# A change to a kernel

A Trainium2 kernel in Tile. Each change is traced through the code before it is run; then its result is given, and at the end why.

## The inputs

From the reference program:

~~~python
D_MODEL = 1024
BATCH = 1
SEQ = 1024
DEPTH = 1
GRID_W = 64
CTX_LEN = 256
N_MIXERS = 2
N_MOD = 6
NORM_EPS = 1e-6
NA_HEADS = 16
NA_HEAD_DIM = D_MODEL // NA_HEADS
NA_WIN_H = 8
NA_WIN_W = 16
HY_FILTER_WIDTH = 64
HY_EMB_DIM = 33
HY_BANDS = (HY_EMB_DIM - 1) // 2
HY_SHORT_WIDTH = 3
HY_DECAY_TARGET = 1e-2
HY_SHORT_DECAY_PCT = 0.3
HY_LONG_DECAY_PCT = 1.5
D_FF = 2816
FFN_CONV_WIDTH = 3
kernel_name = 'hybrid_na_hyena_diffusion_block'
~~~

The reference program's inputs, by name, type and shape:

~~~text
x: float32 [1, 1024, 1024]
c: float32 [1, 1024]
ctx: float32 [1, 256, 1024]
c_ctx: float32 [1024]
l0_w_mod: float32 [1024, 6144]
l0_b_mod: float32 [6144]
l0_norm1: float32 [1024]
l0_norm2: float32 [1024]
l0_na_w_qkv: float32 [1024, 3072]
l0_na_q_gain: float32 [64]
l0_na_k_gain: float32 [64]
l0_na_rpb: float32 [16, 15, 31]
l0_na_w_o: float32 [1024, 1024]
l0_ffn_w_up: float32 [1024, 5632]
l0_ffn_conv_w: float32 [3, 2816]
l0_ffn_conv_b: float32 [2816]
l0_ffn_w_down: float32 [2816, 1024]
l1_w_mod: float32 [1024, 6144]
l1_b_mod: float32 [6144]
l1_norm1: float32 [1024]
l1_norm2: float32 [1024]
l1_hy_w_in: float32 [1024, 3072]
l1_hy_b_in: float32 [3072]
l1_hy_short_w: float32 [3, 3072]
l1_hy_short_b: float32 [3072]
l1_hy_f_w1: float32 [33, 64]
l1_hy_f_b1: float32 [64]
l1_hy_f_w2: float32 [64, 64]
l1_hy_f_b2: float32 [64]
l1_hy_f_w3: float32 [64, 64]
l1_hy_f_b3: float32 [64]
l1_hy_f_wout: float32 [64, 2048]
l1_hy_f_freq: float32 [64]
l1_hy_d_bias: float32 [1024]
l1_hy_w_out: float32 [1024, 1024]
l1_hy_b_out: float32 [1024]
l1_ffn_w_up: float32 [1024, 5632]
l1_ffn_conv_w: float32 [3, 2816]
l1_ffn_conv_b: float32 [2816]
l1_ffn_w_down: float32 [2816, 1024]
~~~

## The kernel

This version passes the check below.

~~~python
from contextlib import ExitStack
import numpy as np
import concourse.bass as bass
import concourse.tile as tile
from concourse import mybir
from concourse.masks import make_identity
from concourse._compat import with_exitstack
F32 = mybir.dt.float32
F32R = mybir.dt.float32r
AF = mybir.ActivationFunctionType
ALU = mybir.AluOpType
AX = mybir.AxisListType
PSUM = bass.MemoryType.PSUM
DRAM = bass.MemoryType.DRAM
P = 128
D = 1024
KC = D // P
SEQ = 1024
CTX = 256
ROWS, COLS = 16, 64
NB = 8
WH, WW = 8, 16
HEADS = 16
DH = 64
NPAIR = HEADS // 2
DFF = 2816
NF = DFF // P
EPS = 1e-6
SCALE = DH ** -0.5
NT = NB + CTX // P
TORD = [NB, NB + 1] + list(range(NB))
BIG = 1e30
HALF = 512
MW = 256
AHEAD = 1
WB = 21
FT = -1
WS = 512
TP = [0, 1, 4, 5, 2, 6, 3, 7]
LORD = [0, 1, 4, 5, 2, 3, 6, 7]
GROUPS = [2, 3, 3, 3]
LA, LB = 3, 2
DA, DB = (2, 1, 7), (2, 1, 7)
UA = 6
EV, LD, NLD = 4, (0,), 4
WL = (1, 3, 5, 7)
NA = ()
WD, SQD = range(8), ()
LAG = 1
DG = (1,)
HP_ = (3, 5, 6)
RL = 6
WORD = (1, 2, 5, 6, 7, 3, 4)
DORD = (2, 1, 5, 6, 3, 7, 4)
@with_exitstack
def block_kernel(ctx, tc, x, ctxt, cc, w_mod, b_col, b_row, n1, n2, w_qkv, gains, rpb_t, mask_i, mask_r, w_o,
                 w_up, conv_w, conv_b, w_down, comb, out):
    nc = tc.nc
    PE, ACT, DVE, POOL, SP = nc.tensor, nc.scalar, nc.vector, nc.gpsimd, nc.sync
    def pool(name, bufs=1, space=None, side=None):
        kw = {}
        if space is not None:
            kw["space"] = space
        if side is not None:
            kw["side"] = side
        if space is not DRAM:
            kw["reuse_waits"] = "tile"
        return tc.tile_pool(name=name, bufs=bufs, **kw)
    def f(ap):
        return ap.bitcast(F32)
    xv = x.rearrange("(r b j) d -> b r j d", r=ROWS, b=NB, j=8)
    ov = out.rearrange("(r b j) d -> b r j d", r=ROWS, b=NB, j=8)
    const = ctx.enter_context(pool("const"))
    dram = ctx.enter_context(pool("dram", space=DRAM))
    ident = const.tile([P, P], F32, name="ident")
    make_identity(nc, ident)
    ones = const.tile([P, 1], F32, name="ones")
    POOL.memset(ones, 1.0)
    mhalf = const.tile([P, 4], F32, name="mhalf")
    POOL.memset(mhalf, -0.5)
    cc_sb = const.tile([P, KC, 2], F32, name="cc_sb")
    SP.dma_start(out=cc_sb, in_=cc)
    cs = const.tile([P, KC, 2], F32, name="cs")
    ACT.activation(cs, cc_sb, AF.Exp, scale=-1.0)
    DVE.tensor_scalar(cs, cs, 1.0, None, ALU.add)
    DVE.reciprocal(cs, cs)
    DVE.tensor_tensor(cs, cs, cc_sb, ALU.mult)
    c4 = const.tile([P, KC, 2, 2], F32R, name="c4")
    DVE.tensor_copy(c4[:, :, 0, :], cs)
    DVE.tensor_tensor(c4[:, :, 1, :], cs, f(c4[:, :, 0, :]), ALU.subtract)
    s1 = const.tile([P, KC, 2], F32, name="s1")
    b1 = const.tile([P, KC, 2], F32, name="b1")
    s2 = const.tile([P, KC], F32, name="s2")
    b2 = const.tile([P, KC], F32, name="b2")
    o_dram = dram.tile([NPAIR, P, SEQ], F32, name="o_dram")
    g_dram = dram.tile([2, D], F32, name="g_dram")
    x1_dram = dram.tile([NB, P, D], F32, name="x1_dram")
    act_dram = dram.tile([NF // 2, P, 7, HALF], F32, name="act_dram")
    big = ctx.enter_context(pool("big", side="right"))
    SLOTS = dict(gb=1, t4=2, wa=6, wx=2, r4=1, rh=4, rl=4)
    def slot(tag, name, dt=F32R, shape=(P, D)):
        return big.tile(list(shape), dt, tag=tag, bufs=SLOTS[tag], name=name)
    order = ["gb", "t4", "t4"] + ["wa"] * 6 + ["wx"] * 2 + ["r4"] + ["rh"] * 4 + ["rl"] * 4
    hth, htl = {}, {}
    for i, t in enumerate(TORD):
        hth[t] = slot(order[2 * i], f"hth{t}", shape=(P, KC, P))
        htl[t] = slot(order[2 * i + 1], f"htl{t}", shape=(P, KC, P))
    wm = w_mod.rearrange("(k p) n -> p k n", p=P)
    wpool = ExitStack()
    wsb = wpool.enter_context(pool("wsb", side="right"))
    pstack = ctx.enter_context(ExitStack())
    ps = pstack.enter_context(pool("ps", space=PSUM))
    wq = {}
    wraw = {}
    def fetch_w(p, k):
        wraw[p, k] = wsb.tile([P, 3 * P], F32, tag="w", bufs=WB, name=f"wraw{p}_{k}")
        SP.dma_start(out=wraw[p, k], in_=w_qkv[p, k])
    def prep_w(p, k, raw=None):
        if raw is None:
            raw = wraw.pop((p, k))
        wh = wsb.tile([P, 3 * P], F32R, tag="w", bufs=WB, name=f"wh{p}_{k}")
        wl = wsb.tile([P, 3 * P], F32R, tag="w", bufs=WB, name=f"wl{p}_{k}")
        if p == 0 and k in WD:
            DVE.tensor_copy(wh, raw)
        else:
            ACT.activation(wh, raw, AF.Copy)
        (DVE if p and k in WL else POOL).tensor_tensor(wl, raw, f(wh), ALU.subtract)
        wq[p, k] = (wh, wl)
    def norm_rows(t, sq, ss, sqd=False):
        if sqd:
            DVE.tensor_tensor_reduce(out=sq, in0=t, in1=t, scale=1.0, scalar=0.0, op0=ALU.mult, op1=ALU.add,
                                     accum_out=ss)
        else:
            ACT.activation(sq, t, AF.Square, accum_out=ss)
        DVE.tensor_scalar(ss, ss, 1.0 / D, EPS, ALU.mult, ALU.add)
        POOL.tensor_tensor(ss, ss, mhalf[:, 0:1], ALU.pow)
    att = ExitStack()
    sa = att.enter_context(pool("sa"))
    xin = {}
    def load_x(t):
        xt = sa.tile([P, D], F32, tag="pt", bufs=4, name=f"xt{t}")
        if t < NB:
            SP.dma_start(out=xt, in_=xv[t])
        else:
            SP.dma_start(out=xt, in_=ctxt[(t - NB) * P:(t - NB + 1) * P, :])
        xin[t] = xt
    def stats_x(t):
        ss = const.tile([P, 1], F32, tag="ss", bufs=3, name=f"ss{t}")
        norm_rows(xin[t], htl[t].rearrange("p a b -> p (a b)"), ss, t in SQD)
        DVE.tensor_scalar(xin[t], xin[t], ss, None, ALU.mult)
    def transpose_x(t):
        for g in range(2):
            pt = ps.tile([P, 4, P], F32, tag="tr", bufs=3, name=f"pt{t}_{g}")
            for k in range(4):
                PE.transpose(pt[:, k, :], xin[t][:, (4 * g + k) * P:(4 * g + k + 1) * P], ident)
            v = sa.tile([P, 4, P], F32, tag="p", bufs=4, name=f"hv{t}_{g}")
            j = 0 if t < NB else 1
            for k in range(4):
                kk = 4 * g + k
                sc, sh = s1[:, kk, j:j + 1], b1[:, kk, j:j + 1]
                if kk < EV:
                    DVE.tensor_scalar(v[:, k, :], pt[:, k, :], sc, sh, ALU.mult, ALU.add)
                else:
                    ACT.activation(v[:, k, :], pt[:, k, :], AF.Identity, bias=sh, scale=sc)
            hh = hth[t][:, 4 * g:4 * g + 4, :]
            ACT.activation(hh, v, AF.Copy)
            (DVE if g in LD or t in TORD[:NLD] else POOL).tensor_tensor(htl[t][:, 4 * g:4 * g + 4, :], v, f(hh), ALU.subtract)
    with pool("sm") as sm:
        segs = [1024, 1536, 0, 512]
        MB, PTM = 8, (8, 9, 10)
        AH = MB + len(PTM)
        mraw = {}
        def load_m(i):
            si, k2 = divmod(i, 4)
            if i in PTM:
                mraw[i] = sa.tile([P, 2, HALF], F32, tag="pt", bufs=4, name=f"mraw{i}")
            else:
                mraw[i] = sm.tile([P, 2, HALF], F32, tag="mraw", bufs=MB, name=f"mraw{i}")
            SP.dma_start(out=mraw[i], in_=wm[:, 2 * k2:2 * k2 + 2, segs[si]:segs[si] + HALF])
        def load_w(i):
            raw = sm.tile([P, 2, 3 * P], F32, tag="mraw", bufs=MB, name=f"wr0_{i}")
            SP.dma_start(out=raw, in_=w_qkv[0, 2 * i:2 * i + 2].rearrange("k p n -> p k n"))
            for k in range(2):
                prep_w(0, 2 * i + k, raw[:, k, :])
        for i in range(MB):
            load_m(i)
        load_x(TORD[0])
        for i in range(MB, AH):
            load_m(i)
        comb_sb = const.tile([4, 2], F32, name="comb_sb")
        SP.dma_start(out=comb_sb, in_=comb)
        bcol = const.tile([P, 48], F32, name="bcol")
        SP.dma_start(out=bcol, in_=b_col)
        n1c = const.tile([P, KC], F32, name="n1c")
        SP.dma_start(out=n1c, in_=n1)
        n2c = const.tile([P, KC], F32, name="n2c")
        SP.dma_start(out=n2c, in_=n2)
        gain_sb = const.tile([P, 2], F32, name="gain_sb")
        SP.dma_start(out=gain_sb, in_=gains)
        cw = const.tile([P, NF, 3], F32, name="cw")
        SP.dma_start(out=cw, in_=conv_w)
        cb = const.tile([P, NF], F32, name="cb")
        SP.dma_start(out=cb, in_=conv_b)
        qg = const.tile([P, 1], F32, name="qg")
        DVE.tensor_scalar(qg, gain_sb[:, 0:1], -SCALE, None, ALU.mult)
        kg = gain_sb[:, 1:2]
        pc = ps.tile([P, 2, KC, 2], F32, tag="po", bufs=1, name="pc")
        for si in range(4):
            pm = ps.tile([4, HALF], F32, tag="pq", bufs=2, name=f"pm{si}")
            for k2 in range(4):
                i = 4 * si + k2
                mh = sm.tile([P, 2, HALF], F32R, tag="mh", bufs=2, name=f"mh{i}")
                ml = sm.tile([P, 2, HALF], F32R, tag="ml", bufs=2, name=f"ml{i}")
                ACT.activation(mh, mraw[i], AF.Copy)
                DVE.tensor_tensor(ml, mraw[i], f(mh), ALU.subtract)
                if i + AH < 16:
                    load_m(i + AH)
                if 16 <= i + AH < 20:
                    load_w(i + AH - 16)
                if i in PTM:
                    load_x(TORD[1 + i - PTM[0]])
                for k in range(2):
                    kk = 2 * k2 + k
                    lw = c4[:, kk, :, :].rearrange("p a b -> p (a b)")
                    PE.matmul(pm, lw, mh[:, k, :], start=(kk == 0), stop=False)
                    PE.matmul(pm, lw, ml[:, k, :], start=False, stop=(kk == KC - 1))
                if i in (13, 14):
                    stats_x(TORD[i - 13])
            row = sm.tile([4, HALF], F32, tag="mrow", bufs=1, name=f"mrow{si}")
            ACT.activation(row, pm, AF.Copy)
            for k in range(4):
                PE.matmul(pc[:, si // 2, 4 * (si % 2) + k, :], row[:, k * P:(k + 1) * P], comb_sb, start=True,
                          stop=True)
            if si == 1:
                DVE.tensor_tensor(s1, pc[:, 0], bcol[:, 8:16].unsqueeze(2).broadcast_to([P, KC, 2]), ALU.add)
                DVE.scalar_tensor_tensor(s1, s1, 1.0, n1c.unsqueeze(2).broadcast_to([P, KC, 2]), ALU.add, ALU.mult)
            if si == 3:
                DVE.tensor_tensor(b1, pc[:, 1], bcol[:, 0:8].unsqueeze(2).broadcast_to([P, KC, 2]), ALU.add)
    sb = att.enter_context(pool("att"))
    mi = sb.tile([P, 3 * P], F32, name="mi")
    SP.dma_start(out=mi, in_=mask_i)
    mr = sb.tile([P, ROWS], F32, name="mr")
    SP.dma_start(out=mr, in_=mask_r)
    bias = sb.tile([P, 5, 2 * P], F32, name="bias")
    POOL.memset(bias[:, 0, :], 0.0)
    pth, ptl = [], []
    def make_pt():
        for i in range(2):
            for l in (pth, ptl):
                l.append(sa.tile([P, 6, 2, P], F32R, tag="pt", bufs=4, name=f"pt{i}_{len(ptl)}"))
                POOL.memset(f(l[i][:, 0, 1, :]), 0.0)
                POOL.memset(f(l[i][:, 3, 0, :]), 0.0)
    qd, kst, vt = {}, {}, {}
    kn = {}
    kdone = set()
    def qkv_gen(p):
        late = []
        for t in TORD:
            c0 = 0 if t < NB else P
            pq = ps.tile([P, 3 * P], F32, tag="pq", bufs=2, name=f"pq{p}_{t}")
            for k in range(KC):
                wh, wl = wq[p, k]
                PE.matmul(pq[:, c0:], hth[t][:, k, :], wh[:, c0:], start=(k == 0), stop=False)
                yield 1
                PE.matmul(pq[:, c0:], hth[t][:, k, :], wl[:, c0:], start=False, stop=False)
                yield 1
                PE.matmul(pq[:, c0:], htl[t][:, k, :], wh[:, c0:], start=False, stop=(k == KC - 1))
                if p + 1 == NPAIR and k == 0 and t in (2, 3, 4, 5):
                    wo_prep(t - 2)
                if t == TORD[FT] and k == 0 and p + 1 < NPAIR:
                    for j in range(WB - 16):
                        fetch_w(p + 1, j)
                if t == TORD[-1] and p + 1 < NPAIR:
                    prep_w(p + 1, k)
                    if k + WB - 16 < KC:
                        fetch_w(p + 1, k + WB - 16)
                yield 1
                if k == 3 and late:
                    for x in k_stack(p, late.pop()):
                        yield x
            n = (2 * P - c0) // DH
            sq = sb.tile([P, 4, DH], F32, tag="qsq", bufs=1, name=f"qsq{p}_{t}")
            ss = sb.tile([P, 4], F32, tag="qss", bufs=3, name=f"qss{p}_{t}")
            ACT.activation(sq[:, 4 - n:, :], pq[:, c0:2 * P].rearrange("p (h d) -> p h d", d=DH), AF.Square)
            DVE.tensor_reduce(ss[:, 4 - n:], sq[:, 4 - n:, :], axis=AX.X, op=ALU.add)
            DVE.tensor_scalar(ss[:, 4 - n:], ss[:, 4 - n:], 1.0 / DH, EPS, ALU.mult, ALU.add)
            POOL.tensor_tensor(ss[:, 4 - n:], ss[:, 4 - n:], mhalf[:, 4 - n:], ALU.pow)
            for h in range(2):
                v = sb.tile([P, 2, DH], F32R, tag="v", bufs=23, name=f"v{p}_{h}_{t}")
                pv = pq[:, 2 * P + h * DH:2 * P + (h + 1) * DH]
                ACT.activation(v[:, 0, :], pv, AF.Copy)
                DVE.tensor_tensor(v[:, 1, :], pv, f(v[:, 0, :]), ALU.subtract)
                vt[p, h, t] = v
                if t < NB:
                    q = sb.tile([P, 2, DH], F32, tag="q", bufs=14, name=f"q{p}_{h}_{t}")
                    DVE.tensor_tensor(q, pq[:, h * DH:(h + 1) * DH].unsqueeze(1).broadcast_to([P, 2, DH]),
                                      ss[:, h:h + 1].unsqueeze(2).broadcast_to([P, 2, DH]), ALU.mult)
                    qd[p, h, t] = q
            g, i = t // 2, t % 2
            if i == 0:
                kn[p, g] = sb.tile([P, 2, P], F32, tag="kn", bufs=2, name=f"kn{p}_{g}")
            DVE.tensor_tensor(kn[p, g][:, i, :].rearrange("p (h d) -> p h d", d=DH),
                              pq[:, P:2 * P].rearrange("p (h d) -> p h d", d=DH),
                              ss[:, 2:4].unsqueeze(2).broadcast_to([P, 2, DH]), ALU.mult)
            if t == TORD[0]:
                for h in range(2):
                    kst[p, h] = sb.tile([P, NT * P], F32R, tag="k", bufs=4, name=f"k{p}_{h}")
            if i == 1:
                late.append(g)
        for x in k_stack(p, late.pop()):
            yield x
    def k_stack(p, g):
        pt = ps.tile([P, 2, P], F32, tag="tr", bufs=3, name=f"kt{p}_{g}")
        for m in range(2):
            PE.transpose(pt[:, m, :], kn[p, g][:, m, :], ident)
        yield 2
        kdone.add((p, g))
        for h in range(2):
            a, b = h * DH, (h + 1) * DH
            o = DH - a
            ks = kst[p, h][:, g * 2 * P:(g + 1) * 2 * P].rearrange("p (m n) -> p m n", n=P)
            ACT.activation(ks[a:b], pt[a:b], AF.Copy, scale=kg[a:b])
            DVE.scalar_tensor_tensor(ks[o:o + DH], pt[a:b], kg[a:b], f(ks[a:b]), ALU.mult, ALU.subtract)
    def build_bias(hd):
        rt = sb.tile([P, 3, P], F32, tag="rpb", bufs=1, name=f"rpb{hd}")
        SP.dma_start(out=rt, in_=rpb_t[hd])
        m4 = mr.unsqueeze(2).broadcast_to([P, ROWS, 8])
        def part(i, j0):
            for j in range(2):
                POOL.tensor_tensor(bias[:, i, j * P:(j + 1) * P].rearrange("p (r c) -> p r c", c=8), m4,
                                   rt[:, j0 + j, :].rearrange("p (r c) -> p r c", c=8), ALU.subtract)
        part(3, 1)
        POOL.tensor_tensor(bias[:, 1:3, :].rearrange("p a b -> p (a b)")[:, :3 * P], mi,
                           rt.rearrange("p a b -> p (a b)"), ALU.subtract)
        part(4, 0)
    qst, pn, ctr = {}, {}, {}
    def stage_a(p, h, u):
        pt = ps.tile([P, 2, P], F32, tag="tr", bufs=3, name=f"qt{p}_{h}_{u}")
        for i in range(2):
            PE.transpose(pt[:, i, :], qd[p, h, 2 * u + i].rearrange("p a b -> p (a b)"), ident)
        qh = sb.tile([P, 2, P], F32R, tag="qh", bufs=2, name=f"qh{p}_{h}_{u}")
        ql = sb.tile([P, 2, P], F32R, tag="ql", bufs=2, name=f"ql{p}_{h}_{u}")
        ACT.activation(qh, pt, AF.Copy, scale=qg)
        DVE.scalar_tensor_tensor(ql, pt, qg, f(qh), ALU.mult, ALU.subtract)
        qst[p, h, u] = (qh, ql)
    def stage_b(p, h, t):
        qh, ql = qst[p, h, t // 2]
        lo, hi = max(t - 1, 0), min(t + 2, NB)
        nl = (hi - lo) * P
        s = ps.tile([P, 1024], F32, tag="s", bufs=1, name=f"s{p}_{h}_{t}")
        k = kst[p, h]
        for i, qq in enumerate((qh, ql)):
            PE.matmul(s[:, HALF:HALF + nl], qq[:, t % 2, :], k[:, lo * P:hi * P], start=(i == 0), stop=(i == 1))
            PE.matmul(s[:, HALF - CTX:HALF], qq[:, t % 2, :], k[:, SEQ:SEQ + CTX], start=(i == 0), stop=(i == 1))
        n = CTX + nl
        w = sa.tile([P, 640], F32, tag="p", bufs=4, name=f"p{p}_{h}_{t}")
        m = sb.tile([P, 3], F32, tag="m", bufs=4, name=f"m{p}_{h}_{t}")
        src, dst = s[:, CTX:CTX + n], w[:, :n]
        if t == 0 or t == NB - 1:
            e = 3 if t == 0 else 4
            bb = bias[:, 0:e + 1:e, :]
            src, dst = (a.rearrange("p (a b) -> p a b", b=CTX) for a in (src, dst))
        else:
            bb = bias.rearrange("p a b -> p (a b)")[:, :n]
        DVE.tensor_tensor_reduce(out=dst, in0=src, in1=bb, scale=1.0, scalar=3e38, op0=ALU.add, op1=ALU.min,
                                 accum_out=m[:, 0:1])
        ACT.activation(w[:, :n], w[:, :n], AF.Exp, bias=m[:, 0:1], scale=-1.0, accum_out=m[:, 1:2])
        DVE.reciprocal(m[:, 2:3], m[:, 1:2])
        if t in NA:
            ACT.activation(w[:, :n], w[:, :n], AF.Copy, scale=m[:, 2:3])
        else:
            POOL.tensor_tensor(w[:, :n], w[:, :n], m[:, 2:3].broadcast_to([P, n]), ALU.mult)
        pn[p, h, t] = w
    def stage_c(p, h, t):
        u, i = t // 2, t % 2
        lo, hi = max(t - 1, 0), min(t + 2, NB)
        nb = hi - lo
        b0 = lo - (2 * u - 1)
        w = pn.pop((p, h, t))
        th, tl = pth[useq_[p, h, u]], ptl[useq_[p, h, u]]
        pl = ps.tile([P, 3, P], F32, tag="tr", bufs=3, name=f"pl{p}_{h}_{t}")
        for j in range(nb):
            PE.transpose(pl[:, j, :], w[:, CTX + j * P:CTX + (j + 1) * P], ident)
        if i == 0:
            ctr[0] = ps.tile([P, 2, 2, P], F32, tag="tr", bufs=3, name=f"pc{p}_{h}_{u}")
        pc = ctr[0]
        for j in range(2):
            PE.transpose(pc[:, j, i, :], w[:, j * P:(j + 1) * P], ident)
        dh, dl = th[:, b0:b0 + nb, i, :], tl[:, b0:b0 + nb, i, :]
        ACT.activation(dh, pl[:, :nb, :], AF.Copy)
        DVE.tensor_tensor(dl, pl[:, :nb, :], f(dh), ALU.subtract)
        if i == 1:
            ACT.activation(th[:, 4:6], pc, AF.Copy)
            DVE.tensor_tensor(tl[:, 4:6], pc, f(th[:, 4:6]), ALU.subtract)
    def stage_d(p, h, u):
        th, tl = pth[useq_[p, h, u]], ptl[useq_[p, h, u]]
        po = ps.tile([P, 2 * P], F32, tag="po", bufs=1, name=f"po{p}_{h}_{u}")
        blks = [(j, 2 * u - 1 + j) for j in range(4) if 0 <= 2 * u - 1 + j < NB] + [(4, NB), (5, NB + 1)]
        for m, (j, kb) in enumerate(blks):
            v = vt[p, h, kb].rearrange("p a b -> p (a b)")
            PE.matmul(po, v, th[:, j].rearrange("p a b -> p (a b)"), start=(m == 0), stop=False)
            PE.matmul(po, v, tl[:, j].rearrange("p a b -> p (a b)"), start=False, stop=(m == len(blks) - 1))
        a, b = h * DH, (h + 1) * DH
        o = DH - a
        tmp = sb.tile([P, 2 * P], F32, tag="ot", bufs=1, name=f"ot{p}_{h}_{u}")
        res = sb.tile([P, 2 * P], F32, tag="or", bufs=2, name=f"or{p}_{h}_{u}")
        ACT.activation(tmp[a:b], po[o:o + DH], AF.Copy)
        DVE.tensor_tensor(res[a:b], po[a:b], tmp[a:b], ALU.add)
        SP.dma_start(out=o_dram[p, a:b, u * 2 * P:(u + 1) * 2 * P], in_=res[a:b])
    def mod_gen():
        order = [2, 3, 4, 5]
        for sgi in order:
            for hf in range(D // MW):
                s0 = sgi * D + hf * MW
                acc = sb.tile([P, MW], F32, tag="macc", bufs=1, name=f"macc{s0}")
                for k in range(KC):
                    raw = sb.tile([P, MW], F32, tag="mraw", bufs=2, name=f"mr{s0}_{k}")
                    SP.dma_start(out=raw, in_=wm[:, k, s0:s0 + MW])
                    if k == 0:
                        DVE.tensor_scalar(acc, raw, cs[:, k, 0:1], None, ALU.mult)
                    else:
                        DVE.scalar_tensor_tensor(acc, raw, cs[:, k, 0:1], acc, ALU.mult, ALU.add)
                    yield
                nk = MW // P
                if sgi in (2, 5):
                    pm = ps.tile([P, MW], F32, tag="tr", bufs=3, name=f"pmr{s0}")
                    br = sb.tile([1, MW], F32, tag="or", bufs=2, name=f"br{s0}")
                    SP.dma_start(out=br, in_=b_row[:, s0:s0 + MW])
                    PE.matmul(pm[0:1, :], ones, acc, start=True, stop=True)
                    DVE.tensor_tensor(br, pm[0:1, :], br, ALU.add)
                    gi = 0 if sgi == 2 else 1
                    SP.dma_start(out=g_dram[gi:gi + 1, hf * MW:(hf + 1) * MW], in_=br)
                else:
                    pm = ps.tile([P, nk], F32, tag="tr", bufs=3, name=f"pmc{s0}")
                    for k in range(nk):
                        PE.matmul(pm[:, k:k + 1], acc[:, k * P:(k + 1) * P], ones, start=True, stop=True)
                    dst = (b2 if sgi == 3 else s2)[:, nk * hf:nk * (hf + 1)]
                    DVE.tensor_tensor(dst, pm, bcol[:, sgi * 8 + nk * hf:sgi * 8 + nk * (hf + 1)], ALU.add)
                    if sgi == 4:
                        DVE.scalar_tensor_tensor(dst, dst, 1.0, n2c[:, nk * hf:nk * (hf + 1)], ALU.add, ALU.mult)
                yield
    xpool = ctx.enter_context(ExitStack())
    x1, wo, g1b, xsb = {}, [], [], []
    HP = NPAIR // 2
    def wo_prep(p):
        if not g1b:
            g1b.append(slot("gb", "g1b", F32))
            SP.dma_start(out=g1b[0], in_=g_dram[0:1, :].broadcast_to([P, D]))
        raw = slot("t4", f"wor{p}", F32)
        SP.dma_start(out=raw, in_=w_o[p * P:(p + 1) * P, :])
        lo, hi = slice(0, WS), slice(WS, D)
        DVE.tensor_tensor(raw[:, lo], raw[:, lo], g1b[0][:, lo], ALU.mult)
        POOL.tensor_tensor(raw[:, hi], raw[:, hi], g1b[0][:, hi], ALU.mult)
        wh = slot(("wa" if p < HP - 1 else "wx") if p < HP else "rh", f"woh{p}")
        wl = slot(("wa" if p < HP - 1 else "wx") if p < HP else "rl", f"wol{p}")
        ACT.activation(wh, raw, AF.Copy)
        DVE.tensor_tensor(wl[:, lo], raw[:, lo], f(wh[:, lo]), ALU.subtract)
        POOL.tensor_tensor(wl[:, hi], raw[:, hi], f(wh[:, hi]), ALU.subtract)
        wo.append((wh, wl))
    def wo_part(t, half):
        raw = slot("r4", f"oraw{half}_{t}", F32, (P, HP, P))
        SP.dma_start(out=raw, in_=o_dram[half * HP:(half + 1) * HP, :, t * P:(t + 1) * P].rearrange("a p n -> p a n"))
        ohl = slot("t4", f"ohl{half}_{t}", shape=(P, 2, HP, P))
        oh, ol = ohl[:, 0], ohl[:, 1]
        ACT.activation(oh, raw, AF.Copy)
        (POOL if half else DVE).tensor_tensor(ol, raw, f(oh), ALU.subtract)
        for hf in range(2):
            c = slice(hf * HALF, (hf + 1) * HALF)
            py = ps.tile([P, HALF], F32, tag="pq", bufs=2, name=f"py{half}_{t}_{hf}")
            for i in range(HP):
                wh, wl = wo[half * HP + i]
                PE.matmul(py, oh[:, i, :], wh[:, c], start=(i == 0), stop=False)
                PE.matmul(py, oh[:, i, :], wl[:, c], start=False, stop=False)
                PE.matmul(py, ol[:, i, :], wh[:, c], start=False, stop=(i == HP - 1))
            DVE.tensor_tensor(x1[t][:, c], py, x1[t][:, c], ALU.add)
    def wo_first():
        wpool.close()
        xsb.append(xpool.enter_context(pool("xsb", side="right")))
        x1.update((t, xsb[0].tile([P, D], F32, tag="x1", bufs=NB, name=f"x1_{t}")) for t in TP)
        for i, t in enumerate(TP):
            SP.dma_start(out=x1[t], in_=xv[t])
            wo_part(t, 0)
            if i < HP:
                wo_prep(HP + i)
            yield 20
    steps = [(p, h, t) for p in range(NPAIR) for h in range(2) for t in range(NB)]
    steps[-NB:] = [(NPAIR - 1, 1, t) for t in LORD]
    useq_ = {}
    for p, h, t in steps:
        useq_.setdefault((p, h, t // 2), len(useq_) % 2)
    mg = mod_gen()
    fill = qkv_gen(0)
    stats_x(TORD[2])
    for i, t in enumerate(TORD):
        transpose_x(t)
        if i + 4 < NT:
            load_x(TORD[i + 4])
        if i + 3 < NT:
            stats_x(TORD[i + 3])
        if i >= AHEAD:
            while (0, 1, TORD[i - AHEAD]) not in vt:
                next(fill)
    make_pt()
    def filler(n):
        while n > 0:
            c = next(fill, None)
            if c is None:
                return
            n -= c
    def need(p, h, t):
        while (p, h, min(t + 1, NB - 1)) not in vt or (p, min(t + 1, NB - 1) // 2) not in kdone:
            filler(1)
    build_bias(0)
    need(0, 0, 1)
    stage_a(0, 0, 0)
    ns = len(steps)
    for si in range(ns + 4):
        if si < ns:
            p, h, t = steps[si]
            need(p, h, t)
            if h == 0 and t == 5:
                filler(10 ** 6)
                fill = qkv_gen(p + 1) if p + 1 < NPAIR else wo_first()
            stage_b(p, h, t)
            if si % NB == NB - 1 and 2 * p + h + 1 < HEADS:
                build_bias(2 * p + h + 1)
        if si + 1 < ns and steps[si + 1][2] % 2 == 0:
            p, h, t = steps[si + 1]
            need(p, h, t)
            stage_a(p, h, t // 2)
        filler(6)
        if 0 <= si - 2 < ns:
            stage_c(*steps[si - 2])
        filler(5)
        if 0 <= si - 3 < ns and steps[si - 3][2] % 2 == 1:
            p, h, t = steps[si - 3]
            stage_d(p, h, t // 2)
        filler(5)
        next(mg, None)
        if si % 4:
            next(mg, None)
    for _ in mg:
        pass
    filler(10 ** 6)
    att.close()
    ff = ctx.enter_context(ExitStack())
    usb = ff.enter_context(pool("ffn"))
    BT = {}
    btags = ["bA"] * 12 + ["bB"] * 10 + ["wa"] * 6
    for i, op in enumerate(WORD):
        for j in range(4):
            tag = btags[4 * i + j]
            hl, kk = ("h", "l")[j // 2], j % 2
            if tag == "wa":
                BT[op, hl, kk] = slot(tag, f"b{op}{hl}{kk}", shape=(P, 2, HALF))
            else:
                BT[op, hl, kk] = usb.tile([P, 2, HALF], F32R, tag=tag, bufs=12 if tag == "bA" else 10,
                                          name=f"b{op}{hl}{kk}")
    def h2_tile(t):
        SP.dma_start(out=x1_dram[t], in_=x1[t])
        xn = slot("wx", f"xn{t}", F32)
        ss = const.tile([P, 1], F32, tag="ss", bufs=3, name=f"ss2{t}")
        norm_rows(x1[t], xn, ss)
        DVE.tensor_scalar(xn, x1[t], ss, None, ALU.mult)
        v = x1[t].rearrange("p (k n) -> p k n", n=P)
        for g in range(2):
            pt = ps.tile([P, 4, P], F32, tag="tr", bufs=3, name=f"pt2{t}_{g}")
            for k in range(4):
                PE.transpose(pt[:, k, :], xn[:, (4 * g + k) * P:(4 * g + k + 1) * P], ident)
            for k in range(4):
                kk = 4 * g + k
                if g == 0:
                    DVE.tensor_scalar(v[:, kk, :], pt[:, k, :], s2[:, kk:kk + 1], b2[:, kk:kk + 1], ALU.mult, ALU.add)
                else:
                    ACT.activation(v[:, kk, :], pt[:, k, :], AF.Identity, bias=b2[:, kk:kk + 1],
                                   scale=s2[:, kk:kk + 1])
        return v
    def split_b(op, m, src):
        c = slice(m * P, (m + 1) * P)
        for kk in range(2):
            h, l = BT[op, "h", kk][:, :, c], BT[op, "l", kk][:, :, c]
            r = src[:, 2 * kk:2 * kk + 2, :]
            ACT.activation(h, r, AF.Copy)
            (POOL if op in HP_ else DVE).tensor_tensor(l, r, f(h), ALU.subtract)
    NP2 = NF // 2
    lo_, hi_ = slice(0, HALF), slice(HALF, SEQ)
    uraw, uop = {}, {}
    parts = [(i, part) for i in range(NP2) for part in (1, 0)]
    useq = [(0, 1, 1), (0, 1, 2), (0, 0, 1), (0, 0, 2)] + [(0, part, op) for part in (1, 0) for op in WORD[2:]]
    useq += [(i, part, op) for i, part in parts[2:] for op in WORD]
    cnt = [0]
    def xslot(name, dt=F32, shape=(P, 2, HALF)):
        return xsb[0].tile(list(shape), dt, tag="x1", bufs=NB, name=name)
    uld = {}
    def load_up(i, part, m):
        if (i, part, m) not in uld:
            n = f"ur{i}_{part}_{m}"
            r = uld[i, part, m] = slot("gb", n, F32, (P, 2, HALF)) if (i, part, m) == (0, 0, 0) else xslot(n)
            SP.dma_start(out=r, in_=w_up[part, 2 * i + m].rearrange("p (a k) n -> p a (k n)", a=2))
        return uld[i, part, m]
    def raw_up(i, part):
        r = [load_up(i, part, m) for m in range(2)] + [xslot(f"ur{i}_{part}_2")]
        a11, a12, a21, a22, t1, t2 = (r[m // 2][:, m % 2] for m in range(6))
        DVE.tensor_tensor(t1, a21, a22, ALU.add)
        DVE.tensor_tensor(a21, a11, a21, ALU.subtract)
        DVE.tensor_tensor(t2, t1, a11, ALU.subtract)
        uraw[i, part] = {1: a11, 2: a12, 6: t2, 5: t1, 7: a21, 3: a12, 4: a22}
    def prep_up(i, part, op):
        if (i, part) == (0, 1) and op in (1, 2):
            s = xslot(f"u{i}_{part}_{op}", F32R)
        else:
            s = slot(("rh", "rl")[cnt[0] % 2], f"u{i}_{part}_{op}", shape=(P, 2, HALF))
            cnt[0] += 1
        r = uraw[i, part]
        if op == 3:
            DVE.tensor_tensor(r[3], r[2], r[6], ALU.subtract)
        ACT.activation(s[:, 0], r[op], AF.Copy)
        POOL.tensor_tensor(s[:, 1], r[op], f(s[:, 0]), ALU.subtract)
        uop[i, part, op] = s
        if op == 4 and parts.index((i, part)) + 2 < len(parts):
            raw_up(*parts[parts.index((i, part)) + 2])
    vv = {}
    def combine(t):
        if t < 4:
            split_b(1, t, vv[t][:, :4])
            split_b(2, t, vv[t][:, 4:])
        else:
            m = t - 4
            b11, b21, b12, b22 = vv[m][:, :4], vv[m][:, 4:], vv[t][:, :4], vv[t][:, 4:]
            split_b(3, m, b22)
            if m == 3:
                w = [slot("wx", f"w{i}", F32) for i in range(2)]
                t3, t1, t2, t4 = (w[i // 2].rearrange("p (k n) -> p k n", n=P)[:, 4 * (i % 2):4 * (i % 2) + 4]
                                  for i in range(4))
            else:
                t3, t1, t2, t4 = b22, b12, b11, b21
            e = DVE if m == 3 else POOL
            e.tensor_tensor(t3, b22, b12, ALU.subtract)
            DVE.tensor_tensor(t1, b12, b11, ALU.subtract)
            e.tensor_tensor(t2, t3, b11, ALU.add)
            DVE.tensor_tensor(t4, b21, t2, ALU.subtract)
            split_b(7, m, t3)
            split_b(5, m, t1)
            split_b(6, m, t2)
            split_b(4, m, t4)
            if t == 5:
                raw_up(0, 1)
                prep_up(0, 1, 1)
            if t == 6:
                prep_up(0, 1, 2)
    load_up(0, 0, 0)
    for n, t in enumerate(TP):
        wo_part(t, 1)
        vv[t] = h2_tile(t)
        if n >= LAG:
            combine(TP[n - LAG])
    for n in range(NB - LAG, NB):
        combine(TP[n])
    raw_up(0, 0)
    tmp00 = xslot("tmp0_0")
    def up_mm(s, op, bank, start):
        w = s.rearrange("p a (k n) -> p a k n", n=P)
        for k in range(4):
            bh, bl = (BT[op, hl, k // 2][:, k % 2, :] for hl in ("h", "l"))
            for n, (a, b) in enumerate(((w[:, 0, k], bh), (w[:, 0, k], bl), (w[:, 1, k], bh))):
                PE.matmul(bank, a, b, start=(start and k == 0 and n == 0), stop=(k == 3 and n == 2),
                          skip_group_check=True)
    def up_part(i, part, res):
        if part:
            x, y, z = (ps.tile([P, HALF], F32, tag="tr", bufs=3, name=f"pg{i}_{j}") for j in range(3))
        else:
            x, y, z = (ps.tile([P, HALF], F32, tag=tg, bufs=n, name=f"pa{i}_{j}")
                       for j, (tg, n) in enumerate((("pq", 2), ("pq", 2), ("po", 1))))
        tmp = tmp00 if (i, part) == (0, 0) else slot("r4", f"tmp{i}_{part}", F32, (P, 2, HALF))
        u2, p5 = tmp[:, 0], tmp[:, 1]
        p1 = res[0][:, lo_] if part else p5
        if (i, part) == (0, 0):
            p1 = late_p1
        w = sw[:, lo_ if part else hi_]
        def put(row, c, bank, other, tmp):
            o = res[row][:, c]
            if part:
                DVE.tensor_tensor(o, bank, other, ALU.add)
                return
            DVE.tensor_tensor(tmp, bank, other, ALU.add)
            if (i, row) == (0, 0) and c is lo_:
                late.append((o, tmp))
            else:
                DVE.tensor_tensor(o, tmp, o, ALU.mult)
        for op in WORD:
            bank = {1: x, 6: x, 2: z, 5: y, 3: y, 7: w, 4: w}[op]
            up_mm(uop.pop((i, part, op)), op, bank, op in (1, 2, 5, 7))
            if op in (1, 6, 5):
                ACT.activation({1: p1, 6: u2, 5: p5}[op], bank, AF.Copy)
            if op == 7:
                DVE.tensor_tensor(p5, bank, p5, ALU.add)
            if op in (2, 7, 3, 4):
                put(*{2: (0, lo_, z, p1, p1), 7: (1, hi_, u2, p5, p5), 3: (0, hi_, y, u2, p5),
                      4: (1, lo_, w, u2, u2)}[op])
            yield
    def conv(fc, g, y):
        ACT.activation(y, g, AF.Identity, bias=cb[:, fc:fc + 1], scale=cw[:, fc, 1:2])
        y8, g8 = (a.rearrange("p (m j) -> p m j", j=8) for a in (y, g))
        w0, w2 = cw[:, fc, 0:1], cw[:, fc, 2:3]
        R = ROWS
        def tap(o, i, w):
            DVE.scalar_tensor_tensor(o, i, w, o, ALU.mult, ALU.add)
        tap(y8[:, :, 1:], g8[:, :, :7], w0)
        tap(y8[:, R:, 0:1], g8[:, :-R, 7:8], w0)
        tap(y8[:, 1:R, 0:1], g8[:, (NB - 1) * R:NB * R - 1, 7:8], w0)
        tap(y8[:, :, :7], g8[:, :, 1:], w2)
        tap(y8[:, :-R, 7:8], g8[:, R:, 0:1], w2)
        tap(y8[:, (NB - 1) * R:NB * R - 1, 7:8], g8[:, 1:R, 0:1], w2)
        ACT.activation(y, y, AF.Gelu)
    AI = {1: 0, 2: 1, 4: 2, 5: 3, 6: 4, 7: 5, 3: 6}
    def finish(i, y):
        SP.dma_start(out=act_dram[i, :, 0, :], in_=y[0][:, lo_])
        SP.dma_start(out=act_dram[i, :, 1:3, :], in_=y[1].rearrange("p (a b) -> p a b", b=HALF))
        sa_ = slot("wx", f"sa{i}", F32, (P, 2, HALF))
        sb_ = slot("wx", f"sb{i}", F32, (P, 2, HALF))
        DVE.tensor_tensor(sa_[:, 0], y[0][:, hi_], y[1][:, hi_], ALU.add)
        DVE.tensor_tensor(sa_[:, 1], sa_[:, 0], y[0][:, lo_], ALU.subtract)
        DVE.tensor_tensor(sb_[:, 0], y[0][:, lo_], y[0][:, hi_], ALU.subtract)
        DVE.tensor_tensor(sb_[:, 1], y[1][:, lo_], sa_[:, 1], ALU.subtract)
        SP.dma_start(out=act_dram[i, :, 3:5, :], in_=sa_)
        SP.dma_start(out=act_dram[i, :, 5:7, :], in_=sb_)
    sw = ps.tile([P, SEQ], F32, tag="s", bufs=1, name="sw")
    late_p1 = usb.tile([P, HALF], F32, name="late_p1")
    nprep, gens, g, y, late = 2, {}, {}, {}, []
    for k, (i, part, op) in enumerate(useq):
        while nprep < min(k + 1 + UA, len(useq)):
            prep_up(*useq[nprep])
            nprep += 1
        if (i, part) not in gens:
            if part:
                g[i] = [slot("wx", f"g{i}_{m}", F32) for m in range(2)]
                y[i] = [slot("t4", f"y{i}_{m}", F32) for m in range(2)]
            gens[i, part] = up_part(i, part, g[i] if part else y[i])
        next(gens[i, part])
        if op == WORD[-1]:
            if part:
                for m in range(2):
                    conv(2 * i + m, g[i][m], y[i][m])
                for o, p in late:
                    DVE.tensor_tensor(o, p, o, ALU.mult)
                late.clear()
            else:
                finish(i, y[i])
                if i == 0:
                    g2b = slot("gb", "g2b", F32)
                    SP.dma_start(out=g2b, in_=g_dram[1:2, :].broadcast_to([P, D]))
    xt = ps.tile([P, 2, HALF], F32, tag="s", bufs=1, name="dx")
    tr = [ps.tile([P, HALF], F32, tag="tr", bufs=3, name=f"dtr{j}") for j in range(3)]
    pq = [ps.tile([P, HALF], F32, tag="pq", bufs=2, name=f"dpq{j}") for j in range(2)]
    po = ps.tile([P, HALF], F32, tag="po", bufs=1, name="dpo")
    X = [tr[0], tr[1], tr[2], xt[:, 0]]
    Y = [pq[0], pq[1], po, xt[:, 1]]
    acc = []
    groups, c0 = [], 0
    for n in GROUPS:
        groups.append(list(range(c0, c0 + n)))
        c0 += n
    seq = [(n, op) for n in range(len(groups)) for op in DORD]
    raws, opa, opb = {}, {}, {}
    rt = [0]
    def load_raw(c):
        for m in range(2):
            if rt[0] % 14 < 8:
                r = xsb[0].tile([P, D], F32, tag="x1", bufs=NB, name=f"dr{c}_{m}")
            else:
                r = slot("wa", f"dr{c}_{m}", F32)
            rt[0] += 1
            fc = 2 * c + m
            SP.dma_start(out=r, in_=w_down[fc * P:(fc + 1) * P, :])
            (DVE if m in DG else POOL).tensor_tensor(r, r, g2b, ALU.mult)
            raws[c, m] = r
    def prep_a(q):
        n, op = seq[q]
        for c in groups[n]:
            s = usb.tile([P, 2, HALF], F32R, tag="bA", bufs=12, name=f"da{c}_{op}")
            SP.dma_start(out=f(s[:, 1]), in_=act_dram[c, :, AI[op], :])
            ACT.activation(s[:, 0], f(s[:, 1]), AF.Copy)
            (DVE if op in DA else POOL).tensor_tensor(s[:, 1], f(s[:, 1]), f(s[:, 0]), ALU.subtract)
            opa[op, c] = s
    def prep_b(q):
        n, op = seq[q]
        if q == 0:
            for c in groups[0]:
                load_raw(c)
        if op == RL and n + 1 < len(groups):
            for c in groups[n + 1]:
                load_raw(c)
        for c in groups[n]:
            s = usb.tile([P, 2, HALF], F32R, tag="bB", bufs=10, name=f"db{c}_{op}")
            r0, r1 = raws[c, 0], raws[c, 1]
            b11, b12, b21, b22 = r0[:, lo_], r0[:, hi_], r1[:, lo_], r1[:, hi_]
            if op == 5:
                DVE.tensor_tensor(b12, b12, b11, ALU.subtract)
            if op == 6:
                DVE.tensor_tensor(b12, b22, b12, ALU.subtract)
            if op == 7:
                DVE.tensor_tensor(b22, b12, b11, ALU.subtract)
            if op == 4:
                DVE.tensor_tensor(b21, b21, b12, ALU.subtract)
            src = {2: b21, 1: b11, 5: b12, 6: b12, 3: b22, 7: b22, 4: b21}[op]
            ACT.activation(s[:, 0], src, AF.Copy)
            (DVE if op in DB else POOL).tensor_tensor(s[:, 1], src, f(s[:, 0]), ALU.subtract)
            opb[op, c] = s
    def down_mm(q):
        n, op = seq[q]
        start, cs_, bank = op in (2, 1, 5), groups[n], (Y if op in (2, 5, 3) else X)
        row, col = {2: (0, 0), 1: (0, 0), 5: (1, 1), 6: (0, 1), 3: (0, 1), 7: (1, 1), 4: (1, 0)}[op]
        last = n == len(groups) - 1
        for j in range(4):
            o = bank[j]
            for ci, c in enumerate(cs_):
                a, b = opa[op, c], opb[op, c]
                ah, al = (a[:, i, j * P:(j + 1) * P] for i in range(2))
                PE.matmul(o, ah, b[:, 0], start=(start and ci == 0), stop=False, skip_group_check=True)
                PE.matmul(o, ah, b[:, 1], start=False, stop=False, skip_group_check=True)
                PE.matmul(o, al, b[:, 0], start=False, stop=(ci == len(cs_) - 1), skip_group_check=True)
            t = j + 4 * row
            d = acc[t][:, col * HALF:(col + 1) * HALF]
            DVE.tensor_tensor(d, o, d, ALU.add)
            if last and op in (1, 3, 7, 4):
                SP.dma_start(out=ov[t, :, :, col * HALF:(col + 1) * HALF], in_=d)
    for q in range(LB):
        prep_b(q)
    for q in range(LA):
        prep_a(q)
    for t in range(NB):
        a_ = slot(("rh", "rl")[t % 2], f"acc{t}", F32)
        SP.dma_start(out=a_, in_=x1_dram[t])
        acc.append(a_)
    for q in range(len(seq)):
        if q + LB < len(seq):
            prep_b(q + LB)
        if q + LA < len(seq):
            prep_a(q + LA)
        down_mm(q)
def kernel(**inputs):
    import concourse.bacc as _bacc
    from concourse.bass_utils import run_bass_kernel_spmd as _run
    g = {k: np.asarray(v) for k, v in inputs.items()}
    ca = np.ascontiguousarray
    def col(v):
        return ca(v.reshape(-1, P).T)
    r, j = np.meshgrid(np.arange(ROWS), np.arange(8), indexing="ij")
    r, j = r.reshape(-1), j.reshape(-1)
    dr = r[None, :] - r[:, None]
    dc = np.stack([8 * b + j[None, :] - j[:, None] for b in (-1, 0, 1)], 1)
    r0 = np.clip(r - WH // 2, 0, ROWS - WH)
    okr = (np.arange(ROWS)[None, :] >= r0[:, None]) & (np.arange(ROWS)[None, :] < r0[:, None] + WH)
    okc = (dc >= -(WW // 2)) & (dc < WW // 2)
    ok = okr[:, r][:, None, :] & okc
    mask_i = np.where(ok, 0.0, BIG).astype(np.float32).reshape(P, 3 * P)
    mask_r = np.where(okr, 0.0, BIG).astype(np.float32)
    ir = np.clip(dr + WH - 1, 0, 2 * WH - 2)[:, None, :]
    ic = np.clip(dc + WW - 1, 0, 2 * WW - 2)
    rpb_t = ca(g["l0_na_rpb"][:, ir, ic])
    wq = g["l0_na_w_qkv"].reshape(KC, P, 3, NPAIR, P).transpose(3, 0, 1, 2, 4).reshape(NPAIR, KC, P, 3 * P)
    wu = g["l0_ffn_w_up"].reshape(KC, P, 2, NF, P).transpose(2, 3, 1, 0, 4)
    cc = np.stack([g["c"].reshape(-1), g["c_ctx"].reshape(-1)], -1).reshape(KC, P, 2).transpose(1, 0, 2)
    gains = np.stack([np.tile(g["l0_na_q_gain"], 2), np.tile(g["l0_na_k_gain"], 2)], -1)
    arrays = dict(
        x=g["x"].reshape(SEQ, D), ctxt=g["ctx"].reshape(CTX, D), cc=cc, w_mod=g["l0_w_mod"],
        b_col=col(g["l0_b_mod"]), b_row=g["l0_b_mod"].reshape(1, -1), n1=col(g["l0_norm1"]), n2=col(g["l0_norm2"]),
        w_qkv=wq, gains=gains, rpb_t=rpb_t, mask_i=mask_i, mask_r=mask_r, w_o=g["l0_na_w_o"], w_up=wu,
        conv_w=g["l0_ffn_conv_w"].reshape(3, NF, P).transpose(2, 1, 0), conv_b=col(g["l0_ffn_conv_b"]),
        w_down=g["l0_ffn_w_down"], comb=np.array([[1, 0], [0, 1], [1, 0], [0, 1]], np.float32))
    nc = _bacc.Bacc("TRN2", target_bir_lowering=False, num_devices=1)
    feeds, args = {}, {}
    for name, a in arrays.items():
        feeds[f"in_{name}_dram"] = ca(a)
        args[name] = nc.dram_tensor(f"in_{name}_dram", a.shape, mybir.dt.from_np(a.dtype), kind="ExternalInput").ap()
    args["out"] = nc.dram_tensor("out_0_dram", (SEQ, D), F32, kind="ExternalOutput").ap()
    with tile.TileContext(nc, schedule_with_timeline_sim=True) as tc:
        block_kernel(tc, **args)
    r = _run(nc, [feeds], core_ids=[0])
    return r.results[0]["out_0_dram"].reshape(1, SEQ, D)
~~~

## The check

Each version is built for the chip and then run in the instruction-level simulator with its race detector on. The run must end, and the outputs must be finite and agree with the reference within bounds. A version can fail by a data race, a semaphore race, a deadlock, NaN or inf, wrong values, a read of memory that it has not written, or a refusal by the build. The simulator fills memory that was never written with NaN and refuses most reads of bytes that still belong to an earlier tile. Tile gives a tile its slot at its first write; tiles of one tag take their slots in the order in which the code first writes them, while other ready work may be reordered; a deadlock over slots is found when the kernel is built.

## Change 1, to the kernel above

~~~diff
--- before.py
+++ after.py
@@ -772,7 +772,6 @@
             rt[0] += 1
             fc = 2 * c + m
             SP.dma_start(out=r, in_=w_down[fc * P:(fc + 1) * P, :])
-            (DVE if m in DG else POOL).tensor_tensor(r, r, g2b, ALU.mult)
             raws[c, m] = r
     def prep_a(q):
         n, op = seq[q]
@@ -820,23 +819,41 @@
                 PE.matmul(o, ah, b[:, 1], start=False, stop=False, skip_group_check=True)
                 PE.matmul(o, al, b[:, 0], start=False, stop=(ci == len(cs_) - 1), skip_group_check=True)
             t = j + 4 * row
-            d = acc[t][:, col * HALF:(col + 1) * HALF]
-            DVE.tensor_tensor(d, o, d, ALU.add)
-            if last and op in (1, 3, 7, 4):
-                SP.dma_start(out=ov[t, :, :, col * HALF:(col + 1) * HALF], in_=d)
+            c = slice(col * HALF, (col + 1) * HALF)
+            d = acc[t][:, c]
+            if n == 0 and op in (2, 5, 6, 4):
+                ACT.activation(d, o, AF.Copy)
+            elif last and op in (1, 3, 7, 4):
+                DVE.tensor_tensor(gt[j % 2], o, g2b[:, c], ALU.mult)
+                DVE.tensor_tensor(d, gt[j % 2], d, ALU.add)
+                SP.dma_start(out=ov[t, :, :, c], in_=d)
+            else:
+                DVE.tensor_tensor(d, o, d, ALU.add)
+            if PRE.get((n, op)) == (row, col):
+                POOL.tensor_tensor(d, d, g2b[:, c], ALU.mult)
+                POOL.tensor_tensor(d, d, x1r[t][:, c], ALU.add)
+    NG = len(GROUPS) - 1
+    PRE = {(NG, 2): (0, 0), (NG, 6): (0, 1), (NG, 5): (1, 1), (NG - 1, 4): (1, 0)}
+    x1r = {}
+    def load_x1():
+        for t in range(NB):
+            x1r[t] = slot("wa", f"x1r{t}", F32) if t < 6 else xsb[0].tile([P, D], F32, tag="x1", bufs=NB,
+                                                                          name=f"x1r{t}")
+            SP.dma_start(out=x1r[t], in_=x1_dram[t])
     for q in range(LB):
         prep_b(q)
     for q in range(LA):
         prep_a(q)
     for t in range(NB):
-        a_ = slot(("rh", "rl")[t % 2], f"acc{t}", F32)
-        SP.dma_start(out=a_, in_=x1_dram[t])
-        acc.append(a_)
+        acc.append(slot(("rh", "rl")[t % 2], f"acc{t}", F32))
+    gt = [slot("r4", "gt", F32, (P, 2, HALF))[:, i] for i in range(2)]
     for q in range(len(seq)):
         if q + LB < len(seq):
             prep_b(q + LB)
         if q + LA < len(seq):
             prep_a(q + LA)
+        if seq[q] == (NG - 1, DORD[-1]):
+            load_x1()
         down_mm(q)
 def kernel(**inputs):
     import concourse.bacc as _bacc
~~~

### Trace

1. The diff, in order.
 - `load_raw`: the multiply of each `w_down` tile by `g2b` is gone.
 - `down_mm`: the single add becomes an ACT copy, a DVE multiply into `gt` plus add, or the old add. Two POOL ops follow when `PRE` matches.
 - `NG`, `PRE`, `x1r`, `load_x1` are new. `load_x1` uses tags `wa` (t 0–5) and `x1` (t 6, 7).
 - `acc` tiles (tags `rh`, `rl`) lose their DMA from `x1_dram`.
 - `gt`: two `slot("r4", ...)` calls, tag `r4`, bufs 1.
 - The main loop calls `load_x1()` at `seq[q] == (NG - 1, DORD[-1])`.

2. Does every accumulator quarter get a first write before it is read? `DORD` is 2, 1, 5, 6, 3, 7, 4. The targets are 2→(0,0), 1→(0,0), 5→(1,1), 6→(0,1), 3→(0,1), 7→(1,1), 4→(1,0). With n=0 the copy branch takes 2, 5, 6, 4, the first op at each of the four targets. Ops 1, 3, 7 then add to bytes already written. No quarter is read unwritten.

3. Is the arithmetic the same? Column scaling commutes with A·B: A·(B·g) is (A·B)·g for each output column. In `prep_b` the combinations mix column halves, but unscaled B gives an unscaled product by the same identities. The scaling then uses `g2b[:, c]` with c the output column slice.
 - (0,0): at n=3 op 2 adds, `PRE` makes d·g + x1, and op 1 adds o·g.
 - (0,1): op 6 adds, `PRE`, then op 3 finishes.
 - (1,1): op 5 adds, `PRE`, then op 7 finishes.
 - (1,0): n=2 op 4 adds, `PRE` at (2,4), then n=3 op 4 finishes.
 Each quarter gets x1 once and g on every term. The n=0 and n=3 branches cannot meet, since `NG` is 3.

4. Names. `c` is the inner loop variable and afterwards the slice; the next j rebinds it through `enumerate(cs_)`, so no stale use exists. `PRE`, `x1r` and `gt` are bound in the enclosing function before the first `down_mm` call. `g2b` is bound when i is 0 in the up loop and no later tile takes tag `gb`, so its longer life conflicts with nothing.

5. Is `x1r` loaded before use, and do slots exist? `load_raw` counts rt 0–21: 0–7 `x1`, 8–13 `wa`, 14–21 `x1`. Group 2 holds rt 10–15 and group 3 holds 16–21.
 - `load_x1` runs at q=(2,4), after `prep_b` of (2,4) two trips earlier, the last reader of group 2.
 - Tiles 0–5 take the six `wa` slots, rt 8–13, all dead by then.
 - Tiles 6 and 7 take the `x1` slots of rt 14 and 15; the other six remain with rt 16–21. This fits exactly 8.
 - `down_mm(q)` with `PRE` (2,4) reads `x1r[4..7]` just afterwards. `x1_dram[t]` was written in `h2_tile`.

6. Operand legality. POOL takes `d`, `g2b` and `x1r`, all SBUF, which respects the rule of the Trainium skill's PSUM page that GpSimd cannot touch PSUM. DVE reads one PSUM input, `o`, per instruction. ACT reads PSUM and writes fp32 SBUF. Shapes are all [P, 512].

7. `gt` needs the most care. The comprehension calls `slot` once per i, so `gt[0]` lies in tile A and `gt[1]` in a second tile B, with one `r4` slot. A is used for j=0, 2 and B for j=1, 3 in ops 1, 3, 7, 4 of n=3. B's first write is at op 1, j=1, and cannot take the slot until A's last access, at op 4, j=2. Is this a cycle, or only a postponement?

8. Follow A's chain without B. A's last access needs the multiply that reads X[2] after op 4's matmul. X[2] is its own PSUM tile (`tr[2]`), X[0] is `tr[0]`. Ops 6, 7, 4 on X[2] need only the earlier reads of X[2]: op 1 (gt A), op 6 (plain add), op 7 (gt A). `acc` tiles differ per t, so acc[2] and acc[6] do not wait for acc[1] or acc[3]. The j=0 chain is alike. Data dependencies on the j=1 chain: none.

9. Could the operand slots tie the chains? Op 6's j=1 matmul waits for op 1's read of X[1], which waits for B. So `opa` and `opb` of op 6 stay held, likewise op 7 and op 4.
 - `bA`: ops 6, 3, 7, 4 need 12 tiles of 12. They fit.
 - `bB`: ops 6, 3, 7 take 9 of 10, and op 4 needs three. One is free, two must come from op 3.
 - Op 3 uses bank Y. Its matmuls wait only for op 5's reads, which use the plain add. Y[3] is `xt[:, 1]`, another bank than X[3] = `xt[:, 0]`. So all four op 3 matmuls can run and release their three tiles, though the DVE reads for j=1, 3 wait. Op 4 then gets its slots.
 
10. Op 4's `prep_b` reads `raws` that op 6's prep modifies; that prep needs no matmul of a blocked column once its own slots are given. Matmul (3,4) j=2 can therefore run, A is released, and B's chain for j=1 and j=3 follows. This order needs PE and DVE to issue ready work past blocked columns, which is allowed; first writes within a tag keep code order. It is slow, and the margin in `bB` is one op's tiles. If a freed slot could not be used in any order, op 4's second tile would meet op 6's held tile.

11. Remaining accesses. A was preceded in `r4` by the `tmp` tiles of the up projection, all finished before. Only the written half of each `gt` tile is read. The output DMA reads `d` after its final add; no later write touches it. `acc` slots in `rh`/`rl` follow the `uop` tiles as before, first written in ascending t.

12. Weighing. Values, coverage, slots for `x1r` and legality hold. The riskiest new access is `DVE.tensor_tensor(gt[j % 2], o, g2b[:, c], ALU.mult)`, whose two tiles share one `r4` slot. It closes on the fact that `bank[j]` and `acc[t]` are separate per j and that op 3's matmuls into `Y` free `bB` tiles. The forecast is a pass, with a build-time slot deadlock as the main alternative.

Verdict before the run: it passes the check (chance of passing: 50 in 100).

### Result

The version deadlocked.

~~~text
DeadlockException: Deadlock detected!
Tile gt_13589 (needed by I-14965, InstTensorTensor from kernel.py::827) is waiting for a slot of tag 'r4' of pool 'big' (bufs=1); all of that tag's slots are held by gt_13588.
Tile da8_4_15073 (needed by I-15074, InstDMACopy from kernel.py::780) is waiting for a slot of tag 'bA' of pool 'ffn' (bufs=12); all of that tag's slots are held by da10_3_14940, da10_5_14780, da10_6_14868, da10_7_15009, da8_3_14932, da8_5_14772, da8_6_14860, da8_7_15001, da9_3_14936, da9_5_14776, da9_6_14864, da9_7_15005.
Tile db9_7_15065 (needed by I-15067, InstActivation from kernel.py::805) is waiting for a slot of tag 'bB' of pool 'ffn' (bufs=10); all of that tag's slots are held by db10_3_14998, db10_5_14856, db10_6_14928, db8_3_14992, db8_5_14848, db8_6_14920, db8_7_15061, db9_3_14995, db9_5_14852, db9_6_14924.
If the tiles on a line above must be live at the same time, raise bufs= for their tag or give some of them another tag.
  line 894, in kernel: with tile.TileContext(nc, schedule_with_timeline_sim=True) as tc:
~~~

## Trying a fix

The message says `gt_13589` waits for the one `r4` slot, held by `gt_13588`. The comprehension calls `slot` for each `i`, making two full `(P, 2, HALF)` tiles, as step 7 saw. `gt[1]` is first written at j=1 of group 3's op 1, while `gt[0]` is still needed at j=2 of op 4. Op 4 cannot get operands: `da8_4` waits on `bA`, held by four ops times three tiles (5, 6, 3, 7), and `db9_7` waits on `bB`, held by 3+3+3+1. Tiles of op 5 are still among the holders, so the release that steps 9 and 10 counted on did not come about. The repair tried here lets both halves live together. One tile already has two `HALF` rows, so slicing it needs no more space than `r4` has.

~~~diff
--- before.py
+++ after.py
@@ -847,5 +847,6 @@
     for t in range(NB):
         acc.append(slot(("rh", "rl")[t % 2], f"acc{t}", F32))
-    gt = [slot("r4", "gt", F32, (P, 2, HALF))[:, i] for i in range(2)]
+    gt_ = slot("r4", "gt", F32, (P, 2, HALF))
+    gt = [gt_[:, i] for i in range(2)]
     for q in range(len(seq)):
         if q + LB < len(seq):
~~~

With one `gt_` tile, `r4` needs one slot, which the finished `tmp` tiles of the up projection free. The j=1 multiply then waits for no later op, so the operand tiles can be released. `gt[0]` and `gt[1]` are disjoint halves, each reused only after its add. The remaining risk is a fault hidden behind this one, in the `x1r` slots (six `wa`, two of eight `x1`) or the reassociated sums; both counts and algebra hold, so a pass is likely. Chance of passing: 88 in 100.

The patched version passed the check.

The pass confirms that one `gt_` tile in `r4` removes the deadlock, and that the `x1r` slots and the reordered sums meet the check; the patched version was not run on a chip. It cures the fault for the check and gives up nothing of the change, since two halves still alternate. One detail of the try is wrong: "Op 4 cannot get operands" fits `da8_4`, but `db9_7` is an operand of op 7.

## Why change 1 failed

Each call of `slot` makes a whole tile, and a tag has only `bufs` slots, each kept until its tile's last use. `SLOTS` gives `r4` one slot, and the message names the tile that holds it. A tile beyond the tag's `bufs` is safe only if what the last use of the tile holding its slot needs, through data or through other slots, can run without it. Before the change, `down_mm` added `o` straight into `d` and asked for no `r4` tile, so nothing there could wait for that slot.

On a chip. The build stops while the instructions are being ordered, so no program exists and nothing reaches a chip.

The trace in hindsight. Step 7 found the right place, B's first write against A's last use at op 4, j=2. Steps 8 to 10 then argued it away.

Step 9 takes the operand tiles of op 5 as released and those of op 3 as soon to be. The message shows both ops holding three tiles in each tag. Why op 5 is held it does not name. Likely its j=3 matmul into `xt[:, 1]` is tied to op 1's pending read of `xt[:, 0]`, in the same tile; step 9 took separate banks to leave no such tie, and the message does not settle that.

Step 8's "Data dependencies on the j=1 chain: none" holds for data alone. An operand tile in `opa` or `opb` serves all four trips of `for j in range(4)`, so a stopped j=1 or j=3 keeps it. Step 9 applied this to ops 6, 7 and 4 only. Step 10 named the thin margin in `bB` and still closed the question; its "Matmul (3,4) j=2 can therefore run" is false, since `da8_4`, an operand of that matmul, never got a slot.

To carry over. When `slot` or `tile` stands inside a comprehension or a loop, count the tiles that it makes against `bufs` for that tag. If they exceed it and an earlier tile is used again after the first write, in code order, of the tile that must take its slot, check that all its last use needs can run without that later tile, including slots held by operand tiles shared across loop trips.
